# MLP buffer layout on SBUF pieces: paired high/low operand tiles, placement of the down-projection inputs, and the tail that normalises into the next layer

A Trainium2 kernel in Tile, reviewed for correctness before it was run.

## The reference

~~~python
import jax, jax.numpy as jnp
from jax import lax
import numpy as np
D_MODEL = 1024
BATCH = 1
SEQ = 1024
DEPTH = 2
HEAD_DIM = 64
N_HEADS_GDN = D_MODEL // 2 // HEAD_DIM
N_HEADS_RWKV = D_MODEL // 2 // HEAD_DIM
W_GDN = N_HEADS_GDN * HEAD_DIM
W_RWKV = N_HEADS_RWKV * HEAD_DIM
CONV_WIDTH = 4
GDN_CHUNK = 64
RWKV_DECAY_LORA = 64
RWKV_ICLR_LORA = 64
RWKV_GATE_LORA = 128
RWKV_GN_EPS = 64e-5
RWKV_IN = 3 * W_RWKV + RWKV_DECAY_LORA + RWKV_ICLR_LORA + RWKV_GATE_LORA
AB_IN = 4 * W_GDN + 2 * N_HEADS_GDN + RWKV_IN
AB_SPLITS = [3 * W_GDN, 4 * W_GDN, 4 * W_GDN + N_HEADS_GDN, 4 * W_GDN + 2 * N_HEADS_GDN]
RWKV_SPLITS = [W_RWKV, 2 * W_RWKV, 3 * W_RWKV, 3 * W_RWKV + RWKV_DECAY_LORA,
               3 * W_RWKV + RWKV_DECAY_LORA + RWKV_ICLR_LORA]
N_HEADS_RET = 8
RET_KEY_DIM = D_MODEL // N_HEADS_RET
RET_VAL_DIM = 2 * RET_KEY_DIM
W_RET_V = N_HEADS_RET * RET_VAL_DIM
RET_IN = 2 * D_MODEL + 2 * W_RET_V
RET_SPLITS = [D_MODEL, 2 * D_MODEL, 2 * D_MODEL + W_RET_V]
RET_CHUNK = 128
RET_GN_EPS = 1e-6
ROPE_BASE = 10000.0
D_FF = 4 * D_MODEL
RMS_EPS = 1e-6
N_EVEN = (DEPTH + 1) // 2
N_ODD = DEPTH // 2
kernel_name = "hybrid_gdn_rwkv7_retention_block"
def rmsnorm(x, w, eps=RMS_EPS):
    xf = x.astype(jnp.float32)
    return xf * lax.rsqrt(jnp.mean(xf * xf, axis=-1, keepdims=True) + eps) * w.astype(jnp.float32)
def l2norm(x, eps=1e-6):
    return x * lax.rsqrt(jnp.sum(x * x, axis=-1, keepdims=True) + eps)
def head_norm(y, eps):
    mean = jnp.mean(y, axis=-1, keepdims=True)
    var = jnp.mean(jnp.square(y - mean), axis=-1, keepdims=True)
    return (y - mean) * lax.rsqrt(var + eps)
def split_heads(x, n_heads):
    return x.reshape(*x.shape[:-1], n_heads, x.shape[-1] // n_heads)
def causal_depthwise_conv(x, w):
    K, C = w.shape
    return lax.conv_general_dilated(x, w[:, None, :].astype(x.dtype), window_strides=(1,),
                                    padding=[(K - 1, 0)], dimension_numbers=('NWC', 'WIO', 'NWC'),
                                    feature_group_count=C)
def gated_delta_rule(q, k, v, beta, g):
    Bsz, T, H, dk = q.shape
    dv = v.shape[-1]
    C = GDN_CHUNK
    N = T // C
    def chunks(a):
        a = jnp.moveaxis(a, 2, 1)
        return a.reshape(Bsz, H, N, C, *a.shape[3:])
    q, k, v, beta, g = (chunks(a) for a in (q * dk ** -0.5, k, v, beta, g))
    gcum = jnp.cumsum(g, axis=-1)
    causal = jnp.tril(jnp.ones((C, C), dtype=bool))
    strict = jnp.tril(jnp.ones((C, C), dtype=bool), -1)
    decay = jnp.exp(jnp.where(causal, gcum[..., :, None] - gcum[..., None, :], -jnp.inf))
    kb = k * beta[..., None]
    kkT = jnp.einsum('bhncd,bhnsd->bhncs', kb, k) * decay
    a_mat = jnp.where(strict, kkT, 0.0) + jnp.eye(C, dtype=kkT.dtype)
    rhs = jnp.concatenate([v * beta[..., None], kb * jnp.exp(gcum)[..., None]], axis=-1)
    sol = lax.linalg.triangular_solve(a_mat, rhs, left_side=True, lower=True, unit_diagonal=True)
    u, w = sol[..., :dv], sol[..., dv:]
    attn = jnp.einsum('bhncd,bhnsd->bhncs', q, k) * decay
    q_dec = q * jnp.exp(gcum)[..., None]
    k_dec = k * jnp.exp(gcum[..., -1:] - gcum)[..., None]
    blk_decay = jnp.exp(gcum[..., -1])
    def step(S, inp):
        u_c, w_c, attn_c, qd_c, kd_c, bd_c = inp
        v_new = u_c - jnp.einsum('bhck,bhkv->bhcv', w_c, S)
        o = jnp.einsum('bhck,bhkv->bhcv', qd_c, S) + jnp.einsum('bhcs,bhsv->bhcv', attn_c, v_new)
        S = S * bd_c[..., None, None] + jnp.einsum('bhck,bhcv->bhkv', kd_c, v_new)
        return S, o
    xs = tuple(jnp.moveaxis(a, 2, 0) for a in (u, w, attn, q_dec, k_dec, blk_decay))
    _, o = lax.scan(step, jnp.zeros((Bsz, H, dk, dv), jnp.float32), xs)
    o = jnp.moveaxis(o, 0, 2).reshape(Bsz, H, T, dv)
    return jnp.moveaxis(o, 1, 2)
def rwkv7_recurrence(r, w, k, v, kk, a):
    Bsz, T, H, d = r.shape
    def step(S, inp):
        r_t, w_t, k_t, v_t, kk_t, a_t = inp
        sa = jnp.einsum('bhvk,bhk->bhv', S, -kk_t)
        S = (S * w_t[:, :, None, :] + sa[..., None] * (kk_t * a_t)[:, :, None, :]
             + v_t[..., None] * k_t[:, :, None, :])
        return S, jnp.einsum('bhvk,bhk->bhv', S, r_t)
    xs = tuple(jnp.moveaxis(t, 1, 0) for t in (r, w, k, v, kk, a))
    _, y = lax.scan(step, jnp.zeros((Bsz, H, d, d), jnp.float32), xs)
    return jnp.moveaxis(y, 0, 1)
def hybrid_ab_mixer(u, w_in, conv_w, a_log, dt_bias, gdn_norm_w, mu, w0, w2, a0, a2, g2,
                    k_k, k_a, r_k, ln_w, ln_b, w_out):
    Bsz, T, _ = u.shape
    p = u @ w_in
    qkv, z, b_raw, alpha_raw, rp = jnp.split(p, AB_SPLITS, axis=-1)
    qkv = jax.nn.silu(causal_depthwise_conv(qkv, conv_w))
    q, k, v = (split_heads(t, N_HEADS_GDN) for t in jnp.split(qkv, 3, axis=-1))
    q, k = l2norm(q), l2norm(k)
    beta = jax.nn.sigmoid(b_raw)
    g = -jnp.exp(a_log.astype(jnp.float32)) * jax.nn.softplus(alpha_raw + dt_bias)
    o = gated_delta_rule(q, k, v, beta, g)
    o = rmsnorm(o, gdn_norm_w) * jax.nn.silu(split_heads(z, N_HEADS_GDN))
    o_a = o.reshape(Bsz, T, W_GDN)
    prev = jnp.pad(rp, ((0, 0), (1, 0), (0, 0)))[:, :-1]
    xs = rp + (prev - rp) * mu
    r, kr, vr, xw, xa, xg = jnp.split(xs, RWKV_SPLITS, axis=-1)
    w_log = -jax.nn.softplus(-(w0 + jnp.tanh(xw) @ w2)) - 0.5
    w_dec = jnp.exp(-jnp.exp(w_log))
    a = jax.nn.sigmoid(a0 + xa @ a2)
    gate = jax.nn.sigmoid(xg) @ g2
    kk = l2norm(split_heads(kr * k_k, N_HEADS_RWKV))
    kr = kr * (1.0 + (a - 1.0) * k_k * 0.0 + (a - 1.0) * k_a) if False else kr * (1.0 + (a - 1.0) * k_a)
    rh, kh, vh, ah, wh = (split_heads(t, N_HEADS_RWKV) for t in (r, kr, vr, a, w_dec))
    y = rwkv7_recurrence(rh, wh, kh, vh, kk, ah)
    y = head_norm(y, RWKV_GN_EPS).reshape(Bsz, T, W_RWKV) * ln_w + ln_b
    bonus = jnp.sum(rh * kh * r_k, axis=-1, keepdims=True) * vh
    o_b = (y + bonus.reshape(Bsz, T, W_RWKV)) * gate
    return jnp.concatenate([o_a, o_b], axis=-1) @ w_out
def rotary_every_two(x, pos):
    d = x.shape[-1]
    angle = 1.0 / (ROPE_BASE ** jnp.linspace(0.0, 1.0, d // 2, dtype=jnp.float32))
    theta = pos[:, None].astype(jnp.float32) * angle
    cos, sin = jnp.cos(theta)[:, None, :], jnp.sin(theta)[:, None, :]
    x1, x2 = x[..., 0::2], x[..., 1::2]
    return jnp.stack([x1 * cos - x2 * sin, x2 * cos + x1 * sin], axis=-1).reshape(x.shape)
def chunkwise_retention(q, k, v):
    Bsz, T, H, dk = q.shape
    dv = v.shape[-1]
    C = RET_CHUNK
    N = T // C
    log_gamma = jnp.log1p(-jnp.exp2(-5.0 - jnp.arange(H, dtype=jnp.float32)))
    def chunks(a):
        return jnp.moveaxis(a, 2, 1).reshape(Bsz, H, N, C, a.shape[-1])
    q, k, v = chunks(q), chunks(k), chunks(v)
    idx = jnp.arange(C, dtype=jnp.float32)
    rel = idx[:, None] - idx[None, :]
    intra = jnp.where(rel >= 0, jnp.exp(log_gamma[:, None, None] * jnp.maximum(rel, 0.0)), 0.0)
    scores = jnp.einsum('bhncd,bhnsd->bhncs', q, k) * intra[:, None]
    inner = jnp.einsum('bhncs,bhnsv->bhncv', scores, v)
    q_dec = q * jnp.exp(log_gamma[:, None] * (idx + 1.0))[:, None, :, None]
    k_dec = k * jnp.exp(log_gamma[:, None] * (C - 1.0 - idx))[:, None, :, None]
    blk = jnp.exp(log_gamma * C)[:, None, None]
    def step(S, inp):
        qd, kd, vc = inp
        o = jnp.einsum('bhck,bhkv->bhcv', qd, S)
        S = S * blk + jnp.einsum('bhck,bhcv->bhkv', kd, vc)
        return S, o
    xs = tuple(jnp.moveaxis(a, 2, 0) for a in (q_dec, k_dec, v))
    _, cross = lax.scan(step, jnp.zeros((Bsz, H, dk, dv), jnp.float32), xs)
    y = inner + jnp.moveaxis(cross, 0, 2)
    return jnp.moveaxis(y.reshape(Bsz, H, T, dv), 1, 2)
def retention_mixer(u, w_in, gn_w, w_out):
    Bsz, T, _ = u.shape
    q, k, v, g = jnp.split(u @ w_in, RET_SPLITS, axis=-1)
    pos = jnp.arange(T)
    q = rotary_every_two(split_heads(q, N_HEADS_RET), pos)
    k = rotary_every_two(split_heads(k, N_HEADS_RET), pos) * RET_KEY_DIM ** -0.5
    y = chunkwise_retention(q, k, split_heads(v, N_HEADS_RET))
    y = head_norm(y, RET_GN_EPS).reshape(Bsz, T, W_RET_V) * gn_w
    return (jax.nn.silu(g) * y) @ w_out
def setup_inputs(seed: int = 0) -> dict:
    key = jax.random.key(seed)
    ks = jax.random.split(key, 27)
    nrm = lambda k, shape, s: jax.random.normal(k, shape, jnp.float32) * s
    gain = lambda k, shape: 1.0 + 0.02 * jax.random.normal(k, shape, jnp.float32)
    col_scale = jnp.concatenate([jnp.ones((4 * W_GDN + N_HEADS_GDN,), jnp.float32),
                                 0.1 * jnp.ones((N_HEADS_GDN,), jnp.float32),
                                 jnp.ones((RWKV_IN,), jnp.float32)])
    dt = jnp.exp(jax.random.uniform(ks[9], (N_EVEN, N_HEADS_GDN), jnp.float32, np.log(1e-3), np.log(1e-1)))
    w0_base = -6.0 + 5.0 * jnp.linspace(0.0, 1.0, W_RWKV, dtype=jnp.float32) ** 0.85
    return {
        'x': nrm(ks[0], (BATCH, SEQ, D_MODEL), 1.0),
        'norm_mix_pre': gain(ks[1], (DEPTH, D_MODEL)),
        'norm_mix_post': gain(ks[2], (DEPTH, D_MODEL)),
        'norm_mlp_pre': gain(ks[3], (DEPTH, D_MODEL)),
        'norm_mlp_post': gain(ks[4], (DEPTH, D_MODEL)),
        'mlp_w_up': nrm(ks[5], (DEPTH, D_MODEL, D_FF), D_MODEL ** -0.5),
        'mlp_w_down': nrm(ks[6], (DEPTH, D_FF, D_MODEL), D_FF ** -0.5),
        'ab_w_in': nrm(ks[7], (N_EVEN, D_MODEL, AB_IN), D_MODEL ** -0.5) * col_scale,
        'gdn_conv_w': nrm(ks[8], (N_EVEN, CONV_WIDTH, 3 * W_GDN), CONV_WIDTH ** -0.5),
        'gdn_a_log': jnp.log(jax.random.uniform(ks[10], (N_EVEN, N_HEADS_GDN), jnp.float32, 1.0, 16.0)),
        'gdn_dt_bias': dt + jnp.log(-jnp.expm1(-dt)),
        'gdn_norm_w': gain(ks[11], (N_EVEN, HEAD_DIM)),
        'rwkv_mu': jax.random.uniform(ks[12], (N_EVEN, RWKV_IN), jnp.float32),
        'rwkv_w0': w0_base + 0.1 * jax.random.normal(ks[13], (N_EVEN, W_RWKV), jnp.float32),
        'rwkv_w2': nrm(ks[14], (N_EVEN, RWKV_DECAY_LORA, W_RWKV), 0.1 * RWKV_DECAY_LORA ** -0.5),
        'rwkv_a0': nrm(ks[15], (N_EVEN, W_RWKV), 0.1),
        'rwkv_a2': nrm(ks[16], (N_EVEN, RWKV_ICLR_LORA, W_RWKV), 0.1 * RWKV_ICLR_LORA ** -0.5),
        'rwkv_g2': nrm(ks[17], (N_EVEN, RWKV_GATE_LORA, W_RWKV), RWKV_GATE_LORA ** -0.5),
        'rwkv_k_k': 0.85 + 0.1 * jax.random.normal(ks[18], (N_EVEN, W_RWKV), jnp.float32),
        'rwkv_k_a': 1.0 + 0.1 * jax.random.normal(ks[19], (N_EVEN, W_RWKV), jnp.float32),
        'rwkv_r_k': nrm(ks[20], (N_EVEN, N_HEADS_RWKV, HEAD_DIM), 0.1),
        'rwkv_ln_w': gain(ks[21], (N_EVEN, W_RWKV)),
        'rwkv_ln_b': nrm(ks[22], (N_EVEN, W_RWKV), 0.02),
        'ab_w_out': nrm(ks[23], (N_EVEN, W_GDN + W_RWKV, D_MODEL), (W_GDN + W_RWKV) ** -0.5),
        'ret_w_in': nrm(ks[24], (N_ODD, D_MODEL, RET_IN), D_MODEL ** -0.5),
        'ret_gn_w': gain(ks[25], (N_ODD, W_RET_V)),
        'ret_w_out': nrm(ks[26], (N_ODD, W_RET_V, D_MODEL), W_RET_V ** -0.5),
    }
def reference(x, norm_mix_pre, norm_mix_post, norm_mlp_pre, norm_mlp_post, mlp_w_up, mlp_w_down,
              ab_w_in, gdn_conv_w, gdn_a_log, gdn_dt_bias, gdn_norm_w,
              rwkv_mu, rwkv_w0, rwkv_w2, rwkv_a0, rwkv_a2, rwkv_g2, rwkv_k_k, rwkv_k_a, rwkv_r_k,
              rwkv_ln_w, rwkv_ln_b, ab_w_out, ret_w_in, ret_gn_w, ret_w_out):
    h = x.astype(jnp.float32)
    for layer in range(DEPTH):
        j = layer // 2
        u = rmsnorm(h, norm_mix_pre[layer])
        if layer % 2 == 0:
            mix = hybrid_ab_mixer(u, ab_w_in[j], gdn_conv_w[j], gdn_a_log[j], gdn_dt_bias[j], gdn_norm_w[j],
                                  rwkv_mu[j], rwkv_w0[j], rwkv_w2[j], rwkv_a0[j], rwkv_a2[j], rwkv_g2[j],
                                  rwkv_k_k[j], rwkv_k_a[j], rwkv_r_k[j], rwkv_ln_w[j], rwkv_ln_b[j], ab_w_out[j])
        else:
            mix = retention_mixer(u, ret_w_in[j], ret_gn_w[j], ret_w_out[j])
        h = h + rmsnorm(mix, norm_mix_post[layer])
        u = rmsnorm(h, norm_mlp_pre[layer])
        f = jnp.square(jax.nn.relu(u @ mlp_w_up[layer])) @ mlp_w_down[layer]
        h = h + rmsnorm(f, norm_mlp_post[layer])
    return h.astype(x.dtype)
_first_inputs = setup_inputs
def setup_inputs(seed=0):
    import zlib
    import numpy as np
    out = dict(_first_inputs(seed))
    spreads = {}
    factors = {'norm_mlp_pre': 2.851,
     'norm_mlp_post': 2.977,
     'gdn_norm_w': 16.083,
     'rwkv_w2': 8.0,
     'rwkv_ln_w': 18.763,
     'rwkv_ln_b': 15.535,
     'ret_gn_w': 42.088,
     'norm_mix_post': 2.78}
    for name, (base, spread) in spreads.items():
        noise = np.random.default_rng([zlib.crc32(name.encode()), seed]).standard_normal(out[name].shape)
        drawn = base * np.exp(spread * noise) if base else spread * noise
        out[name] = __import__('jax').numpy.asarray(drawn.astype(out[name].dtype))
    for name, factor in factors.items():
        out[name] = (out[name] * factor).astype(out[name].dtype)
    return out
_narrow_inputs = setup_inputs
def setup_inputs(seed=0):
    out = dict(_narrow_inputs(seed))
    wider = {'gdn_norm_w': 3.14, 'rwkv_r_k': 5.6, 'rwkv_ln_w': 3.14, 'ret_gn_w': 5.28}
    for name, times in wider.items():
        mean = out[name].mean()
        out[name] = (mean + times * (out[name] - mean)).astype(out[name].dtype)
    return out
_drawn_inputs = setup_inputs
def setup_inputs(seed=0):
    import zlib
    import numpy as np
    out = dict(_drawn_inputs(seed))
    spreads = {}
    factors = {}
    for name, (base, spread) in spreads.items():
        noise = np.random.default_rng([zlib.crc32(name.encode()), seed]).standard_normal(out[name].shape)
        drawn = base * np.exp(spread * noise) if base else spread * noise
        out[name] = __import__('jax').numpy.asarray(drawn.astype(out[name].dtype))
    for name, factor in factors.items():
        out[name] = (out[name] * factor).astype(out[name].dtype)
    return out
~~~

## The kernel before

This version deadlocked:

~~~text
DeadlockException: Deadlock detected!
Tile piece180_75_10110 (needed by I-10125, InstDMACopy from kernel.py::1180) is waiting for a slot of tag 'piece180' of pool 'sbuf' (bufs=1); all of that tag's slots are held by piece180_45_7684.
Tile piece40_88_10143 (needed by I-10207, InstTensorCopy from kernel.py::1000) is waiting for a slot of tag 'piece40' of pool 'sbuf' (bufs=1); all of that tag's slots are held by piece40_58_7995.
Tile piece140_38_7674 (needed by I-7808, InstTensorTensor from kernel.py::217) is waiting for a slot of tag 'piece140' of pool 'sbuf' (bufs=1); all of that tag's slots are held by piece140_37_7673.
Tile piece156_40_7676 (needed by I-7814, InstTensorTensor from kernel.py::217) is waiting for a slot of tag 'piece156' of pool 'sbuf' (bufs=1); all of that tag's slots are held by piece156_39_7675.
If the tiles on a line above must be live at the same time, raise bufs= for their tag or give some of them another tag.
  line 1584, in kernel: with _tile.TileContext(nc, schedule_with_timeline_sim=True) as tc:
~~~

Parts that the change does not touch are left out, as marked.

~~~python
import math
from contextlib import ExitStack
from itertools import count
import numpy as np
import concourse.bass as bass
import concourse.tile as tile
from concourse import mybir
from concourse._compat import with_exitstack
F32 = mybir.dt.float32
F32R = mybir.dt.float32r
BF16 = mybir.dt.bfloat16
I32 = mybir.dt.int32
U32 = mybir.dt.uint32
AF = mybir.ActivationFunctionType
ALU = mybir.AluOpType
AX = mybir.AxisListType
P = 128
D = 1024
T = 1024
KT = D // P
HT = 512
NCH = HT // P
EPS = 1e-6
SHIFT = 38.0
NH_RET = 8
COUNT = count()
V_MU, V_W0, V_A0, V_KK, V_KA, V_RK, V_LNB, V_LNW, V_CONV, V_GNW, V_RGN = 0, 14, 18, 22, 26, 30, 34, 38, 42, 90, 91
V_N = 107
C_ID, C_U, C_BLK, C_HEAD, C_CEN, C_EYE, C_DEC = 0, 128, 512, 640, 768, 896, 1152
C_QD = C_DEC + NH_RET * P
C_KD = C_QD + NH_RET * P
C_COS = C_KD + NH_RET
C_SIN = C_COS + T
C_ABV = C_SIN + T
C_N = C_ABV + P
PIECES = (0, 8, 16, 24, 32, 36, 40, 48, 56, 64, 72, 80, 88, 96, 104, 112, 120, 128, 136, 140,
          148, 156, 164, 172, 180, 188, 196, 204)
class Region:
# ... lines 39 to 43 left out
    def cut(self, n, dt):
# ... lines 45 to 48 left out
        else:
            lo, hi = next(f for f in self.free if 256 * (f[1] - f[0]) >= n)
            self.free.remove((lo, hi))
            o = [self.pool.tile([P, 256 * (hi - lo)], dt, tag=f"piece{lo}", name=f"piece{lo}_{next(COUNT)}"), dt, 0]
# ... lines 53 to 97 left out
):
    nc = tc.nc
    PE, ACT, DVE, POOL, SP = nc.tensor, nc.scalar, nc.vector, nc.gpsimd, nc.sync
    PSUM = bass.MemoryType.PSUM
    uid = [0]
    def mk(pool, shape, tag, dt=F32, **kw):
# ... lines 104 to 106 left out
        return pool.tile(shape, dt, tag=tag, name=f"{tag}_{uid[0]}", **kw)
    glob = ctx.enter_context(tc.tile_pool(name="glob", bufs=1))
    tiny = ctx.enter_context(tc.tile_pool(name="tiny", bufs=4))
    dram = ctx.enter_context(tc.tile_pool(name="dram", bufs=1, space=bass.MemoryType.DRAM))
    sbuf = ctx.enter_context(tc.tile_pool(name="sbuf", bufs=1))
    psum = ctx.enter_context(tc.tile_pool(name="psum", bufs=1, space=PSUM))
    banks = [mk(psum, [P, HT], f"bank{i}") for i in range(8)]
    def region(*spans):
        return Region(sbuf, *spans)
    def bank_area(*ids):
        return Banks([banks[i] for i in ids]).area(len(ids))
    def rows(ap):
# ... lines 119 to 160 left out
    def rsqrt(s, n):
# ... lines 162 to 171 left out
        return y
    def load_row(pool, ap, n, tag, **kw):
        t = mk(pool, [P, n], tag, **kw)
        SP.dma_start(t, ap.partition_broadcast(P))
        return t
    def rms(xt, junk):
        ss = mk(tiny, [P, 1], "ms")
        ACT.activation(junk, xt, AF.Square, accum_out=ss)
# ... lines 180 to 187 left out
        return r
    def post_norm(nrm, nu, f, res, dst, t, wb, junk):
        xt = mk(nrm, [P, D], "nx")
        SP.dma_start(xt, res[t])
# ... lines 192 to 197 left out
        return xt
    def pre_norm(u, xt, wb, psp, sink):
        r = rms(xt, u)
        DVE.scalar_tensor_tensor(out=u, in0=xt, scalar=r, in1=wb, op0=ALU.mult, op1=ALU.mult)
        yield
        for g in range(2):
# ... lines 204 to 207 left out
            sink(g, ps)
    def pair(pool, name):
        return [[mk(pool, [P, 4, HT], f"{name}{n}{g}", F32R) for g in range(2)] for n in "HL"]
    def tiles(u):
        return [[x[k // 4][:, k % 4, :] for k in range(KT)] for x in u]
    def to_pair(u, t):
        tt = slice(t * P, t * P + P)
        def sink(g, ps):
            ACT.copy(u[0][g][:, :, tt], ps)
            DVE.tensor_tensor(out=u[1][g][:, :, tt], in0=ps, in1=u[0][g][:, :, tt], op=ALU.subtract)
        return sink
    def to_dram(stage, tag, t, **kw):
        s = mk(stage, [P, KT, P], tag, **kw)
        def sink(g, ps):
            ACT.copy(s[:, 4 * g : 4 * g + 4, :], ps)
            if g:
# ... lines 224 to 237 left out
    def layer0(meanwhile):
        with ExitStack() as es:
# ... lines 240 to 309 left out
            drs = es.enter_context(tc.tile_pool(name="l0d", bufs=2, space=bass.MemoryType.DRAM))
# ... lines 311 to 427 left out
            def small(hf, r):
# ... lines 429 to 471 left out
                G = mk(cs, [P, 2, NCH, 8], "G", bufs=1)
# ... lines 473 to 487 left out
            def base_inverse(dm, r):
# ... lines 489 to 494 left out
                X = mk(pp, [P, 8, 32], "X", bufs=2)
# ... lines 496 to 510 left out
                TT = TTs[nb[0] % 3]
# ... lines 512 to 559 left out
            def rwkv_a(p, hf, sm, r):
# ... lines 561 to 563 left out
                L = mk(fm, [P, NCH, P], "L")
                EL = mk(fm, [P, NCH, P], "EL", bufs=1)
                EN = L
# ... lines 567 to 590 left out
                AR = mk(pp, [P, NCH, 2, P], "pA")
                KB = mk(pp, [P, 2, HT], "pB")
# ... lines 593 to 624 left out
                MT = mk(pp, [P, 8, P], "MT", bufs=2)
# ... lines 626 to 638 left out
                KBV = mk(pp, [P, 2, NCH, P], "pC")
# ... lines 640 to 655 left out
            def rwkv_c(p, hf, r):
                par = 0
                S = S_r[p]
                AR, Kt, Bt, KBV, rho = r["AR"], r["Kt"], r["Bt"], r["KBV"], r["rho"]
                TT = r["xx"][1]
                yield from full_inverse(r["MT"], r["xx"], r)
                Y = mk(pp, [P, NCH, P], "YO", bufs=2)
                s = mk(tiny, [P, 8], "hs")
                for j in range(NCH):
                    M3 = []
                    for hd in range(2):
# ... lines 667 to 671 left out
                        M = M3s[hd]
# ... lines 673 to 675 left out
                    V = r["Vc"][:, j, :]
# ... lines 677 to 686 left out
                    R = mk(cs, [P, P], "R%d" % par, bufs=1)
# ... lines 688 to 693 left out
                    U = mk(cs, [P, P], "U%d" % par, bufs=1)
# ... lines 695 to 745 left out
            def gdn_a(p, hf, sm, r):
# ... lines 747 to 772 left out
                def squares(a):
# ... lines 774 to 778 left out
                    )
                kf = yield from conv(4 + p, hf, "x", steps(decays))
                yield
                def key1():
                    silu2(kf)
                    ACT.activation(sq, kf, AF.Square)
                def key2():
                    squares(0)
                    ACT.copy(Ktm, to_tm(kf))
                vf = yield from conv(8 + p, hf, "x", steps(key1, key2))
                yield
                vt = []
                def value1():
                    silu2(vf)
                qf = yield from conv(p, hf, "x", steps(value1))
                yield
                cq = mk(pp, [P, 8], "cq")
# ... lines 796 to 798 left out
                VK = mk(pp, [P, 2, NCH, P], "pC")
# ... lines 800 to 803 left out
                def query2():
# ... lines 805 to 812 left out
                    for hd in range(2):
                        POOL.tensor_tensor(out=Dts[hd], in0=Dts[hd], in1=bc(v8(coef)[:, :, hd], P), op=ALU.mult)
                ps = yield from project(1536 + P * p, steps(query1, query2))
                z = mk(pp, [P, HT], "gz", bufs=2)
                ACT.activation(z, ps, AF.Tanh, scale=0.5)
                DVE.scalar_tensor_tensor(out=z, in0=z, scalar=1.0, in1=ps, op0=ALU.add, op1=ALU.mult)
                yield
                MT = mk(pp, [P, 8, P], "MT", bufs=2)
                AT = mk(pp, [P, 8, P], "pB")
                for dst, f in ((MT, kf), (AT, qf)):
                    for hd in range(2):
                        hr = slice(64 * hd, 64 * hd + 64)
                        ps = mk(psb, [P, NCH, P], "ab")
                        for j in range(NCH):
                            sl = slice(j * P, j * P + P)
                            mm(ps[:, j, :], kf[hr, sl], f[hr, sl], True, True)
                        DVE.tensor_tensor(out=dst[:, 4 * hd : 4 * hd + 4], in0=ps, in1=Dts[hd], op=ALU.mult)
                        yield
                    if dst is MT:
                        r["dm"] = base_load(MT)
                kq = mk(pp, [P, 2, NCH, P], "pA")
# ... lines 834 to 840 left out
            def gdn_c(p, hf, r):
                par = 1
                S = S_g[p]
                z = r["z"]
                TT = r["xx"][1]
                yield from full_inverse(r["MT"], r["xx"], r)
                O = mk(pp, [P, NCH, P], "YO", bufs=2)
                s = mk(tiny, [P, 8], "hs")
                for j in range(NCH):
                    first, final = hf == 0 and j == 0, hf == 1 and j == NCH - 1
                    R = mk(cs, [P, P], "R%d" % par, bufs=1)
                    if first:
# ... lines 853 to 863 left out
                    W = mk(cs, [P, P], "U%d" % par, bufs=1)
                    ACT.copy(W, ps)
                    yield
                    if not final:
                        ps = mk(psc, [P, P], "cb")
                        mm(ps, r["Kd"][:, j, :], W, True, True)
                    po = mk(psc, [P, P], "cb")
                    if not first:
                        mm(po, r["qE"][:, j, :], S, True, False)
                    for hd in range(0 if final else 2):
# ... lines 874 to 910 left out
            def stage_a(kind, p, hf, r):
                if kind == 0 and p == 0:
                    if hf:
                        ug = pair(up, "u")
                        for k in range(KT):
                            raw = mk(fm, [P, HT], "x", bufs=4)
# ... lines 917 to 919 left out
                        us[:] = tiles(ug)
                    yield from small(hf, sms[hf])
                yield from (gdn_a if kind else rwkv_a)(p, hf, sms[hf], r)
            def stage_b(kind, p, hf, r):
                yield from base_inverse(r["dm"], r)
            def stage_c(kind, p, hf, r):
                yield from (gdn_c if kind else rwkv_c)(p, hf, r)
            def weave(units, stages, waits, keep):
                def may(k, i):
                    if k == 1:
                        return i == 0 or "xx" in units[i - 1][3]
                    return k == 0 or i - 2 in ended and (i == 0 or "inv" in units[i - 1][3])
                live, ended, n, free, now = [], set(range(-9, 0)), 0, True, 0.0
                while live or n < len(units):
                    if free and n < len(units) and n - keep in ended and (n < 2 or "go" in units[n - 2][3]):
                        live.append([now, 0, n, stages[0](*units[n])])
                        n, free = n + 1, False
# ... lines 937 to 943 left out
                    now += spent[0] - before
                    if wait is not gen:
                        t[0] = now + (waits[k] if wait is None else wait)
                        continue
# ... lines 948 to 956 left out
            for hf in range(2):
                yg = pair(up, "u")
                yH, yL = tiles(yg)
                for k in (k for ks in order for k in ks):
# ... lines 961 to 979 left out
                for c in range(2):
                    pss = [mk(*((psj, [P, HT], "pj") if t % 2 else (psb, [P, HT], "ab"))) for t in range(4)]
                    if hf and c:
                        weight_area(40, 72)
                        ws = [(ks, weights(ks, c)) for ks in order]
                        meanwhile()
                        for t, ps in enumerate(pss):
                            for ks, w in ws:
                                part(ps, t, ks, w)
                            put(ps, t, c)
                            meanwhile()
                    else:
                        for ks in order:
                            w = weights(ks, c)
                            for t, ps in enumerate(pss):
                                part(ps, t, ks, w)
                        for t, ps in enumerate(pss):
                            put(ps, t, c)
    def split_in(area, shape, src, tag, eng=DVE):
        hi, lo = mk(area, shape, tag + "H", F32R), mk(area, shape, tag + "L", F32R)
        ACT.copy(hi, src)
        eng.tensor_tensor(out=lo, in0=src, in1=hi, op=ALU.subtract)
        return hi, lo
    def post_norm_in(nrm, f, res, dst, t, wb, junk):
        xt = mk(nrm, [P, D], "nx")
        SP.dma_start(xt, res[t])
        r = rms(f, junk)
        POOL.tensor_tensor(out=f, in0=f, in1=wb, op=ALU.mult)
        DVE.scalar_tensor_tensor(out=xt, in0=f, scalar=r, in1=xt, op0=ALU.mult, op1=ALU.add)
        SP.dma_start(dst[t], xt)
        return xt
    def mlp(layer, res, mid, dst, late=()):
        if True:
            b11, b21 = ([mk(region((a, a + 16)).area(), [P, 4, HT], f"b{n}{i}", F32R) for i in "HL"]
                        for a, n in ((140, 11), (156, 21)))
            if layer:
                wrow, nrm, tmp = region((24, 32)).area(2), region((32, 40)).area(2), region((172, 180)).area()
                nfa = None
                at = dict(t1=104, t2=120, t3=40, b22=56, t4=88)
                ring, keep = region((180, 204)).area(6), region((16, 24)).area(2)
                late_r = region((72, 80)).area(4)
            else:
                wrow, nrm, tmp = region((32, 40)).area(2), region((180, 188)).area(2), region((24, 32)).area()
                nfa = region((172, 180)).area(2)
                at = dict(t1=104, t2=120, t3=188, b22=72, t4=88)
                ring, keep = region((40, 72)).area(8), region((16, 24)).area(2)
                late_r = region((172, 180)).area(4)
            raws = region((0, 16)).area(2)
            tp = region((136, 140)).area(1)
            psx = bank_area(7, 6, 5, 4)
            psn = bank_area(3, 2)
            ug = [[b11[i], b21[i]] for i in range(2)]
            ops = {"b11": b11, "b21": b21}
            if layer:
                load_u(ug, 0)
            w1 = load_row(wrow, norms[4 * layer + 1], D, "wrow")
            w2 = load_row(wrow, norms[4 * layer + 2], D, "wrow")
            def combine(t):
                tt = slice(t % 4 * P, t % 4 * P + P)
                sh = [P, 4, P]
                if "t1" not in ops:
                    for n, a in at.items():
                        ops[n] = [mk(region((a, a + 16)).area(), [P, 4, HT], f"{n}{i}", F32R) for i in "HL"]
                ts = {}
                def put(n, src, eng):
                    hi, lo = (x[:, :, tt] for x in ops[n])
                    ACT.copy(hi, src)
                    eng.tensor_tensor(out=lo, in0=src, in1=hi, op=ALU.subtract)
                def sink(g, ps):
                    if g == 0:
                        ts["b12"] = mk(tp, sh, "b12")
                        ts["t1"] = mk(tmp, sh, "t1")
                        ACT.copy(ts["b12"], ps)
                        DVE.tensor_tensor(out=ts["t1"], in0=ps, in1=b11[0][:, :, tt], op=ALU.subtract)
                        DVE.tensor_tensor(out=ts["t1"], in0=ts["t1"], in1=b11[1][:, :, tt], op=ALU.subtract)
                        put("t1", ts["t1"], DVE)
                        return
                    for n in ("t2", "t3", "t4"):
                        ts[n] = mk(tmp, sh, n)
                    DVE.tensor_tensor(out=ts["t2"], in0=ps, in1=ts["t1"], op=ALU.subtract)
                    DVE.tensor_tensor(out=ts["t3"], in0=ps, in1=ts["b12"], op=ALU.subtract)
                    put("b22", ps, DVE)
                    put("t2", ts["t2"], DVE)
                    POOL.tensor_tensor(out=ts["t4"], in0=b21[0][:, :, tt], in1=ts["t2"], op=ALU.subtract)
                    put("t3", ts["t3"], POOL)
                    POOL.tensor_tensor(out=ts["t4"], in0=ts["t4"], in1=b21[1][:, :, tt], op=ALU.add)
                    put("t4", ts["t4"], POOL)
                return sink
            def normed(t):
                if layer:
                    f = late[t - 4]
                else:
                    f = mk(nfa, [P, D], "nf")
                    SP.dma_start(f, fd[t])
                junk = mk(tp, [P, HT], "junk").bitcast(BF16)
                xt = post_norm_in(nrm, f, res, mid, t, w1, junk)
                yield
                yield from pre_norm(f, xt, w2, (psx if t < 4 else psn, "pd"),
                                    to_pair(ug, t) if t < 4 else combine(t))
            run = [normed(t) for t in range(8)]
            if layer:
                steps = ((), (4,), (5, 4), (6, 5), (7, 6))
            else:
                steps = ((0, 1, 0, 2, 1, 3, 2), (0, 3), (1,), (2, 4), (3, 5, 4))
            for ts in steps:
                for t in ts:
                    next(run[t], None)
                yield
            def quads(p):
                raw = mk(raws, [P, KT, 2 * P], "raw")
                SP.dma_start(raw, mlp_w_up[layer][:, 2 * P * p : 2 * P * (p + 1)].rearrange("(k p) c -> p k c", p=P))
                return {f"a{f + 1}{k + 1}": raw[:, 4 * k : 4 * k + 4, P * f : P * f + P] for f in range(2) for k in range(2)}
            def operand(src, eng=DVE):
                return split_in(ring, [P, 4, P], src, "op", eng)
            def product(ps, w, u, start, stop):
                for k in range(4):
                    PE.matmul(ps, w[0][:, k, :], u[0][:, k, :], start=start and k == 0, stop=False, skip_group_check=True)
                    PE.matmul(ps, w[0][:, k, :], u[1][:, k, :], start=False, stop=False, skip_group_check=True)
                    PE.matmul(ps, w[1][:, k, :], u[0][:, k, :], start=False, stop=stop and k == 3, skip_group_check=True)
            psu = bank_area(0, 1, 4, 5, 6, 7, 2, 3)
            hd = hds
            def store(p, f, t, r):
                POOL.tensor_tensor(out=r, in0=r, in1=r, op=ALU.mult)
                SP.dma_start(hd[p // 4][f, t][:, p % 4, :], r)
            def first_part(p, q, w11, w12, rs):
                b1 = mk(psu, [P, HT], "pu")
                product(b1, w11, b11, True, False)
                x1 = mk(keep, [P, HT], "x1")
                ACT.copy(x1, b1)
                return b1, x1
            def second_part(p, b1, w12, rs):
                product(b1, w12, b21, False, True)
                r = mk(rs, [P, HT], "r")
                ACT.activation(r, b1, AF.Relu)
                store(p, 0, 0, r)
            begun = []
            for p in range(2):
                q = quads(p)
                begun.append((q, operand(q["a11"]), operand(q["a12"])))
            if layer == 0:
                for t in (6, 5, 4, 7, 6, 5, 7, 6, 7, 7):
                    next(run[t], None)
            else:
                for t in (7, 6, 5, 4, 7, 6, 5, 7, 6, 7):
                    next(run[t], None)
            parts = [first_part(p, begun[p][0], begun[p][1], begun[p][2], keep) for p in range(2)]
            for p in range(2):
# ... lines 1127 to 1129 left out
            for p in range(16):
# ... lines 1131 to 1133 left out
                else:
                    q = quads(p)
                    b1, x1 = first_part(p, q, operand(q["a11"]), None, late_r)
                S = mk(sums, [P, 4, 4, P], "S")
                POOL.tensor_tensor(out=S[:, 0], in0=q["a21"], in1=q["a22"], op=ALU.add)
                POOL.tensor_tensor(out=S[:, 1], in0=S[:, 0], in1=q["a11"], op=ALU.subtract)
                POOL.tensor_tensor(out=S[:, 2], in0=q["a11"], in1=q["a21"], op=ALU.subtract)
                POOL.tensor_tensor(out=S[:, 3], in0=q["a12"], in1=S[:, 1], op=ALU.subtract)
                b6 = mk(psu, [P, HT], "pu")
                product(b6, operand(S[:, 1]), ops["t2"], True, True)
                u2 = mk(us_, [P, HT], "u2")
                DVE.tensor_tensor(out=u2, in0=x1, in1=b6, op=ALU.add)
                b7 = mk(psu, [P, HT], "pu")
                product(b7, operand(S[:, 2]), ops["t3"], True, False)
                u3 = mk(us_, [P, HT], "u3")
                DVE.tensor_tensor(out=u3, in0=u2, in1=b7, op=ALU.add)
                b5 = mk(psu, [P, HT], "pu")
                product(b5, operand(S[:, 0]), ops["t1"], True, False)
                r22 = mk(late_r, [P, HT], "r")
                DVE.tensor_tensor(out=r22, in0=u3, in1=b5, op=ALU.add)
                ACT.activation(r22, r22, AF.Relu)
                store(p, 1, 1, r22)
                if p >= 2:
                    second_part(p, b1, operand(q["a12"]), late_r)
                product(b7, operand(q["a22"]), ops["t4"], False, True)
                r21 = mk(late_r, [P, HT], "r")
                DVE.tensor_tensor(out=r21, in0=u2, in1=b7, op=ALU.add)
                ACT.activation(r21, r21, AF.Relu)
                store(p, 1, 0, r21)
                product(b5, operand(S[:, 3]), ops["b22"], False, True)
                r12 = mk(late_r, [P, HT], "r")
                DVE.tensor_tensor(out=r12, in0=u2, in1=b5, op=ALU.add)
                ACT.activation(r12, r12, AF.Relu)
                store(p, 0, 1, r12)
            place = dict(a11=0, a21=8, b22=140, b12=148, a12=188, b11=196, a22=172, b21=180)
            raw = {n: mk(region((a, a + 8)).area(), [P, 4, HT], n) for n, a in place.items()}
            def fetch(c, *names):
                for n in names:
                    i, j = int(n[1]) - 1, int(n[2]) - 1
                    for s in range(2):
                        if n[0] == "a":
                            src = hd[c][j, i][:, 2 * s : 2 * s + 2, :]
                        else:
                            r0 = 2 * P * (4 * c + 2 * s)
                            src = mlp_w_down[layer][r0 : r0 + 4 * P, HT * j : HT * j + HT].rearrange(
                                "(q f p) d -> f p q d", f=2, p=P)[i]
                        SP.dma_start(raw[n][:, 2 * s : 2 * s + 2, :], src)
            fetch(0, "a11", "a21", "b22", "b12", "b11", "a22", "a12", "b21")
            half = region((24, 32)).area(1)
            ring = region((104, 136), (40, 56)).area(3)
            fp = region((72, 104)).area()
            facc = [mk(fp, [P, D], f"fa{t}") for t in range(8)]
            single = {n: mk(region((a, a + 8)).area(), [P, 4, HT], f"acc{n}") for n, a in ((7, 16), (6, 56), (1, 64))}
            acc = {
                **{n: [x[:, t, :] for t in range(4)] for n, x in single.items()},
                2: [facc[t][:, 0:HT] for t in range(4)], 3: [facc[t][:, HT:D] for t in range(4)],
                4: [facc[t + 4][:, 0:HT] for t in range(4)], 5: [facc[t + 4][:, HT:D] for t in range(4)],
            }
            psd = bank_area(0, 1, 2, 3, 4, 5, 6, 7)
            sh = [P, 2, HT]
            def plus(eng, out, a, b, op=ALU.add):
                eng.tensor_tensor(out=out, in0=a, in1=b, op=op)
            def prepare(n, s, v):
                v = {k: x[:, 2 * s : 2 * s + 2, :] for k, x in raw.items()}
                if n == 7:
                    a, b = mk(half, sh, "s3"), mk(half, sh, "t3")
                    plus(POOL, a, v["a11"], v["a21"], ALU.subtract)
                    plus(POOL, b, v["b22"], v["b12"], ALU.subtract)
                elif n == 5:
                    a, b = v["a21"], v["b12"]
                    plus(POOL, a, a, v["a22"])
                    plus(POOL, b, b, v["b11"], ALU.subtract)
                elif n == 6:
                    a, b = v["a21"], v["b12"]
                    plus(POOL, a, a, v["a11"], ALU.subtract)
                    plus(POOL, b, v["b22"], b, ALU.subtract)
                elif n == 3:
                    a, b = v["a12"], v["b22"]
                    plus(POOL, a, a, v["a21"], ALU.subtract)
                elif n == 4:
                    a, b = v["a22"], v["b12"]
                    plus(POOL, b, b, v["b21"], ALU.subtract)
                else:
                    a, b = (v["a11"], v["b11"]) if n == 1 else (v["a12"], v["b21"])
                return split_in(ring, sh, a, "a"), split_in(ring, sh, b, "b")
            def flush(n, c, t, ps):
                a = acc[n][t]
                if c == 0:
                    ACT.copy(a, ps)
                elif c == 3 and n == 4:
                    plus(DVE, a, a, ps, ALU.subtract)
                else:
                    plus(DVE, a, a, ps)
            def combined(n):
                for t in range(4):
                    v = {k: x[t] for k, x in acc.items()}
                    if n == 7:
                        plus(POOL, v[4], v[7], v[4], ALU.subtract)
                    elif n == 1:
                        plus(POOL, v[2], v[2], v[1])
                    elif n == 5:
                        plus(POOL, v[3], v[3], v[5])
                        plus(POOL, v[5], v[5], v[7])
                    elif n == 6:
                        plus(DVE, v[1], v[1], v[6])
                        plus(DVE, v[3], v[3], v[1])
                        plus(DVE, v[4], v[4], v[1])
                        plus(POOL, v[5], v[5], v[1])
            frees = {5: ("b11",), 6: ("a11",), 3: ("a21", "b22", "a12"), 4: ("b12", "a22", "b21")}
            order = (7, 1, 5, 6, 2, 3, 4)
            run = []
            def end(t):
                for i in range(t, max(t - 3, -1), -1):
                    next(run[i], None)
            for c in range(4):
                for n in order:
                    pss = [mk(psd, [P, HT], "pd") for _ in range(4)]
                    lastn = c == 3 and n in (3, 4)
                    if c == 3 and n == 3:
                        ugn = pair(region((140, 172)).area(), "u") if layer == 0 else None
                        nrm, rowa = region((0, 8)).area(2), region((8, 16)).area(2)
                        stp, jk = region((16, 24)).area(2), region((136, 140)).area(1)
                        w1 = load_row(rowa, norms[4 * layer + 3], D, "wrow")
                        if layer == 0:
                            w2 = load_row(rowa, norms[4], D, "wrow")
                        pst = bank_area(0, 1, 2, 3)
                        def finish(t):
                            junk = mk(jk, [P, HT], "junk").bitcast(BF16)
                            xt = post_norm_in(nrm, facc[t], mid, dst, t, w1, junk)
                            yield
                            if layer == 0:
                                sink = to_pair(ugn, t) if t < 4 else to_dram(stp, "st", t, bufs=2)
                                yield from pre_norm(facc[t], xt, w2, (pst, "tr"), sink)
                        run.extend(finish(t) for t in range(8))
                    for s in range(2):
                        a, b = prepare(n, s, raw)
                        if s and n in frees and c < 3:
                            fetch(c + 1, *frees[n])
                        for t in range(4):
                            tt = slice(t * P, t * P + P)
                            for q in range(2):
                                PE.matmul(pss[t], a[0][:, q, tt], b[0][:, q, :], start=s == 0 and q == 0, stop=False)
                                PE.matmul(pss[t], a[1][:, q, tt], b[0][:, q, :], start=False, stop=False)
                                PE.matmul(pss[t], a[0][:, q, tt], b[1][:, q, :], start=False, stop=s == 1 and q == 1)
                            if s:
                                flush(n, c, t, pss[t])
                                if lastn:
                                    end(t + (4 if n == 4 else 0))
                    if c == 3:
                        combined(n)
            return ugn, [run[i] for i in (7, 6, 7)]
    def layer1(ug, behind, late, meanwhile):
        if True:
            rest, early = region((72, 136)), region((40, 72))
            yp, Yp, sp = region((0, 24)).area(3), region((24, 32)).area(2), region((136, 140)).area(1)
            wp[0] = region((32, 40)).area(2)
            weight_area(172, 204)
            cp, tp = early.area(1), early.area(2)
            fp, hp = rest.area(1), rest.area(2)
            f = [mk(fp, [P, D], f"rf{t}") for t in range(4)]
            late.extend(f)
            psj, psc, pst = bank_area(4, 5, 6), bank_area(1, 2, 3), bank_area(7, 0)
            us = tiles(ug)
            tabs = {}
            def load_table(c, n, pool=None, off=0):
                tabs[c] = mk(pool or cp, [P, n], f"tab{c}")
                SP.dma_start(tabs[c], cst[:, c + off : c + off + n])
# ... lines 1301 to 1305 left out
            S = [mk(fp, [P, 256], f"S{h}") for h in range(NH_RET)]
# ... lines 1307 to 1329 left out
            def output(h, group, by_token=False):
# ... lines 1331 to 1353 left out
                else:
                    for cq in range(4):
                        w = weights(cq)
                        for t in range(4):
                            part(t, cq, w)
            def normed(nrm, w1, w2, t):
                xt = post_norm(nrm, nrm, f[t], h2, h3, t, w1, None)
                yield
                yield from pre_norm(f[t], xt, w2, (pst, "tr"), to_dram(nrm, "st", t, bufs=2))
            pend, steps = [], []
            def step():
                for gen in steps.pop(0) if steps else ():
                    next(gen, None)
            for hf in range(2):
# ... lines 1368 to 1370 left out
                for h in range(NH_RET):
# ... lines 1372 to 1387 left out
                    POOL.tensor_tensor(out=qd[1], in0=t, in1=qd[0], op=ALU.subtract)
                    pt = mk(pst, [P, NCH, P], "tr")
                    nk = NCH - hf
                    for j in range(nk):
# ... lines 1392 to 1402 left out
                    for t2 in range(2):
                        ps = mk(psj, [P, 2, 256], "pj")
                        for t1 in range(2):
                            t = 2 * t2 + t1
                            tt = slice(t * P, t * P + P)
                            for kk in range(KT):
                                wh, wl = ws[kk // 4]
                                mm(ps[:, t1, :], us[0][kk][:, tt], wh[:, kk % 4, :], kk == 0, False)
                                mm(ps[:, t1, :], us[1][kk][:, tt], wh[:, kk % 4, :], False, False)
                                mm(ps[:, t1, :], us[0][kk][:, tt], wl[:, kk % 4, :], False, kk == KT - 1)
                        split_act(v[0][:, 2 * t2 : 2 * t2 + 2, :], v[1][:, 2 * t2 : 2 * t2 + 2, :], ps)
                        step()
# ... lines 1415 to 1431 left out
                    Y = mk(Yp, [P, NCH, 256], "Y")
                    st = mk(tiny, [P, NCH, 2], "st")
                    for j in range(NCH):
                        py = mk(psc, [P, 256], "pc")
                        first, last = hf == 0 and j == 0, hf == 1 and j == NCH - 1
                        mm3(py, sc, v, j, True, first)
                        if not first:
                            sp_ = [mk(sp, [P, 256], f"S{i}", F32R) for i in "HL"]
                            split_act(*sp_, S[h])
                            mm3(py, qd, [a.unsqueeze(1) for a in sp_], j, False, True)
                        ACT.copy(Y[:, j, :], py)
                        b = mk(tiny, [P, 6], "bn")
                        DVE.bn_stats(out=b, in_=Y[:, j, :])
                        DVE.bn_aggr(out=st[:, j, :], in_=b)
                        if last:
                            continue
# ... lines 1448 to 1455 left out
                    var = mk(tiny, [P, NCH], "var")
                    DVE.tensor_scalar(out=var, in0=st[:, :, 1], scalar1=EPS, scalar2=None, op0=ALU.add)
                    rs = rsqrt(var, NCH)
                    for j in range(NCH):
                        DVE.tensor_scalar(
                            out=Y[:, j, :], in0=Y[:, j, :], scalar1=st[:, j, 0:1], scalar2=rs[:, j : j + 1],
                            op0=ALU.subtract, op1=ALU.mult,
                        )
                    if group and pend:
                        output(*pend.pop())
                    if (hf, h) == (1, 0):
# ... lines 1467 to 1469 left out
                    for a in range(2):
                        pt = mk(pst, [P, NCH, P], "tr")
                        for j in range(NCH):
                            PE.transpose(pt[:, j, :], Y[:, j, P * a : P * a + P], ident)
# ... lines 1474 to 1487 left out
                if hf == 0:
                    nrm = region((0, 24)).area(1)
                    w1, w2 = (load_row(nrm, norms[4 + i], D, "wrow", bufs=2) for i in (1, 2))
                    run = [normed(nrm, w1, w2, t) for t in range(4)]
                    steps = [[run[i] for i in range(n - 2, n + 1) if 0 <= i < 4] for n in range(6)]
    m = mlp(0, rows(x), h1, h2)
    layer0(lambda: next(m, None))
# ... lines 1495 to 1499 left out
_ANGLE = (
# ... lines 1501 to 1512 left out
def _constants():
# ... lines 1514 to 1517 left out
    c[:, C_U + P : C_U + 3 * P] = np.tile(idx[:, None] <= idx[None, :], 2)
# ... lines 1519 to 1541 left out
def _layout(i):
    a = {k: np.asarray(v) for k, v in i.items()}
    norms = np.stack([a[n][layer] for layer in range(2)
                      for n in ("norm_mix_pre", "norm_mix_post", "norm_mlp_pre", "norm_mlp_post")])
    cols = [a["rwkv_mu"][0], a["rwkv_w0"][0], a["rwkv_a0"][0], a["rwkv_k_k"][0], a["rwkv_k_a"][0],
# ... lines 1547 to 1570 left out
def kernel(**inputs):
# ... lines 1572 to 1576 left out
    for name, a in _layout(inputs).items():
        a = np.ascontiguousarray(a)
        arrays[f"in_{name}_dram"] = a
        args.append(
            nc.dram_tensor(f"in_{name}_dram", a.shape, mybir.dt.from_np(a.dtype), kind="ExternalInput").ap()
        )
    args.append(nc.dram_tensor("out_0_dram", (T, D), F32, kind="ExternalOutput").ap())
# ... lines 1584 to 1588 left out
~~~

## The change

The change gives each high/low operand pair one shared region, so its two halves land in two different SBUF pieces instead of competing for one. The combination operands are created only when the first combined transpose needs them. The raw down-projection blocks move to pieces whose up-projection tenants are finished. The final normalisation buffers are set up after the last reads of the pieces they take over, so the MLP tail can overlap the last two products.

~~~diff
--- before.py
+++ after.py
@@ -1009,10 +1009,10 @@
         SP.dma_start(dst[t], xt)
         return xt
     def mlp(layer, res, mid, dst, late=()):
         if True:
-            b11, b21 = ([mk(region((a, a + 16)).area(), [P, 4, HT], f"b{n}{i}", F32R) for i in "HL"]
-                        for a, n in ((140, 11), (156, 21)))
+            bs = [region((a, a + 16)).area() for a in (140, 156)]
+            b11, b21 = ([mk(a, [P, 4, HT], f"b{i}", F32R) for i in "HL"] for a in bs)
             if layer:
                 wrow, nrm, tmp = region((24, 32)).area(2), region((32, 40)).area(2), region((172, 180)).area()
                 nfa = None
                 at = dict(t1=104, t2=120, t3=40, b22=56, t4=88)
@@ -1036,17 +1036,18 @@
             w2 = load_row(wrow, norms[4 * layer + 2], D, "wrow")
             def combine(t):
                 tt = slice(t % 4 * P, t % 4 * P + P)
                 sh = [P, 4, P]
-                if "t1" not in ops:
-                    for n, a in at.items():
-                        ops[n] = [mk(region((a, a + 16)).area(), [P, 4, HT], f"{n}{i}", F32R) for i in "HL"]
                 ts = {}
                 def put(n, src, eng):
                     hi, lo = (x[:, :, tt] for x in ops[n])
                     ACT.copy(hi, src)
                     eng.tensor_tensor(out=lo, in0=src, in1=hi, op=ALU.subtract)
                 def sink(g, ps):
+                    if "t1" not in ops:
+                        for n, a in at.items():
+                            area = region((a, a + 16)).area()
+                            ops[n] = [mk(area, [P, 4, HT], f"{n}{i}", F32R) for i in "HL"]
                     if g == 0:
                         ts["b12"] = mk(tp, sh, "b12")
                         ts["t1"] = mk(tmp, sh, "t1")
                         ACT.copy(ts["b12"], ps)
@@ -1164,9 +1165,9 @@
                 r12 = mk(late_r, [P, HT], "r")
                 DVE.tensor_tensor(out=r12, in0=u2, in1=b5, op=ALU.add)
                 ACT.activation(r12, r12, AF.Relu)
                 store(p, 0, 1, r12)
-            place = dict(a11=0, a21=8, b22=140, b12=148, a12=188, b11=196, a22=172, b21=180)
+            place = dict(a11=140, a21=148, b22=0, b12=8, a12=164, b11=156, a22=172, b21=180)
             raw = {n: mk(region((a, a + 8)).area(), [P, 4, HT], n) for n, a in place.items()}
             def fetch(c, *names):
                 for n in names:
                     i, j = int(n[1]) - 1, int(n[2]) - 1
@@ -1248,26 +1249,26 @@
             for c in range(4):
                 for n in order:
                     pss = [mk(psd, [P, HT], "pd") for _ in range(4)]
                     lastn = c == 3 and n in (3, 4)
-                    if c == 3 and n == 3:
-                        ugn = pair(region((140, 172)).area(), "u") if layer == 0 else None
-                        nrm, rowa = region((0, 8)).area(2), region((8, 16)).area(2)
-                        stp, jk = region((16, 24)).area(2), region((136, 140)).area(1)
-                        w1 = load_row(rowa, norms[4 * layer + 3], D, "wrow")
-                        if layer == 0:
-                            w2 = load_row(rowa, norms[4], D, "wrow")
-                        pst = bank_area(0, 1, 2, 3)
-                        def finish(t):
-                            junk = mk(jk, [P, HT], "junk").bitcast(BF16)
-                            xt = post_norm_in(nrm, facc[t], mid, dst, t, w1, junk)
-                            yield
-                            if layer == 0:
-                                sink = to_pair(ugn, t) if t < 4 else to_dram(stp, "st", t, bufs=2)
-                                yield from pre_norm(facc[t], xt, w2, (pst, "tr"), sink)
-                        run.extend(finish(t) for t in range(8))
                     for s in range(2):
                         a, b = prepare(n, s, raw)
+                        if c == 3 and n == 3 and s:
+                            ugn = pair(region((140, 172)).area(), "u") if layer == 0 else None
+                            nrm, rowa = region((16, 24)).area(2), region((0, 8)).area(2)
+                            stp, jk = region((24, 32)).area(2), region((136, 140)).area(1)
+                            w1 = load_row(rowa, norms[4 * layer + 3], D, "wrow")
+                            if layer == 0:
+                                w2 = load_row(rowa, norms[4], D, "wrow")
+                            pst = bank_area(0, 1, 2, 3)
+                            def finish(t):
+                                junk = mk(jk, [P, HT], "junk").bitcast(BF16)
+                                xt = post_norm_in(nrm, facc[t], mid, dst, t, w1, junk)
+                                yield
+                                if layer == 0:
+                                    sink = to_pair(ugn, t) if t < 4 else to_dram(stp, "st", t, bufs=2)
+                                    yield from pre_norm(facc[t], xt, w2, (pst, "tr"), sink)
+                            run.extend(finish(t) for t in range(8))
                         if s and n in frees and c < 3:
                             fetch(c + 1, *frees[n])
                         for t in range(4):
                             tt = slice(t * P, t * P + P)
~~~

## The check

The check is the build for the chip, then a run in the instruction-level simulator with its race detector on. The run must end, and the outputs must be finite and agree with the reference within bounds. The ways it can end:

A. it passes
B. a data race: two accesses to the same memory (SBUF, PSUM or DRAM) that nothing orders, a PSUM bank conflict among them
C. a semaphore race: a wait that different increments can meet, or an increment or clear that is not ordered with a wait and can change what the wait sees
D. deadlock or hang: instructions wait on each other for ever, whether the build finds the cycle, the simulator stops, or the run times out
E. NaN or inf turns up in an output or on the way
F. wrong values: finite, but they differ from the reference by more than the check allows
G. a read of memory that was never written or still holds another tile's data, or an access out of bounds
H. the build refuses the kernel: no space, an operand or instruction that the hardware rules do not allow, or a check of the builder such as low-precision accumulation
I. the chip stops the program with an error

## The review, before the run

**Cause of the old deadlock.** `mk(region((a, a + 16)).area(), ...) for i in "HL"` built a new region per half, so H and L both opened piece 140 (and 156) with bufs=1. The new `bs` list shares one area per pair, so b11 takes 140/148 and b21 takes 156/164. The `at` operands had the same fault and get the same cure inside `sink`. Closed.

**Down-phase slots.** With one buffer per piece tag, a cycle needs an access to an old tile after the first write of its successor in code order.
- a11/a21 (140/148) and b11/a12 (156/164) replace the up-phase b11/b21 pairs, last read by `first_part` and `second_part` at p=15. Safe.
- b22/b12 (0/8) replace `raws`, last read at p=15. Safe.
- The tail block now runs after `prepare(3, 1, raw)` of c=3. By then a11, a21, b11, a12 and b22 have all been copied into the ring, so `ugn` (140–172) and `rowa` (0–8) are free.
- `nrm` (16–24) follows acc7, last read in `combined(5)`. `stp` (24–32) follows `half`, used only by n=7.
- n=4 still needs a22 (172), b12 (8) and b21 (180). None is taken over.

**PSUM.** Group 26 (c=3, n=3) uses banks 0–3 and group 27 uses banks 4–7. The tail's `pst` transposes on banks 0/1 start in `end(2)`, after flushes 0–2. Those on banks 2/3 start in `end(3)`. The mid-group reads of b5 and b7 are tracked by Tile, and the Trainium skill's PSUM page allows a synchronised read of a partial sum.

**Algebra.** The Winograd forms check out in both phases. t4 is stored negated and accumulated. `flush` subtracts for n=4 at c=3, after `combined(7)` has flipped the sign.

**Leftover generators.** `behind` (7, 6, 7) still touches facc[6..7], w2, xt and `stp` while layer 1 starts. `stp` now lies in layer 1's `Yp` piece 24. It is safe only if these steps precede the first Y write, and that code is not shown. This is a residual deadlock risk.

**Least trusted: the `nf` ring in layer 0's `normed`.** `nfa = region((172, 180)).area(2)` holds two [P, D] fp32 buffers of 4 KiB each, which fills the piece. The piece counters in the deadlock message fit areas that hand out fixed views: 46–57 are exactly the ten `at` tiles and the two `raws` pieces, with none opened when `nf` wraps. So nothing in the slot machinery protects a view that is still live when its ring wraps.

The buffer `f` is live over all three steps of a generator. Step 1 loads it and runs `post_norm_in`. Step 2 writes u into it (`pre_norm(f, xt, w2, ...)`, `out=u`). Step 3 transposes it.

The first schedule entry is `(0, 1, 0, 2, 1, 3, 2)`:
- run 0 step 1 takes slot 0 and run 1 step 1 takes slot 1;
- run 0 step 2 leaves u0 in slot 0;
- run 2 step 1 takes slot 0 again, and its `SP.dma_start(f, fd[t])` overwrites u0;
- run 3 step 1 likewise overwrites u1 in slot 1, and run 2 step 2 puts u2 in slot 0.

Only then does `(0, 3)` run step 3 of run 0. It transposes slot 0, which holds u2. Token tile 0 therefore receives u2, and tile 1 receives u3.

Later, `(6, 5, 4, 7, 6, 5, ...)` loads f6 over u4 before run 4's step 3, and f7 over u5 before run 5's. The schedule needs four `nf` buffers and has two.

All these accesses are ordered inside one tile, so neither the race detector nor the stale-tile check objects. Half the MLP's token tiles get finite but wrong inputs. The `nx` ring of two is enough, because xt dies at step 2. In layer 1, `late` and `facc` give each token tile its own buffer.

Chances: A 0.08, B 0.03, C 0.01, D 0.17, E 0.02, F 0.63, G 0.03, H 0.02, I 0.01.

Forecast: F

## The result

The version gave wrong values.

~~~text
output 0 (1, 1024, 1024): relative error 7.629e-01 (under 2e-2 is asked for); farthest at (0, 47, 908): 24.581493377685547 for -3.8456435203552246
~~~

## The repair

A later version passed the same check. Against the failing version:

~~~diff
--- before.py
+++ after.py
@@ -1075,19 +1075,19 @@
                 junk = mk(tp, [P, HT], "junk").bitcast(BF16)
                 xt = post_norm_in(nrm, f, res, mid, t, w1, junk)
                 yield
                 yield from pre_norm(f, xt, w2, (psx if t < 4 else psn, "pd"),
                                     to_pair(ug, t) if t < 4 else combine(t))
             run = [normed(t) for t in range(8)]
             if layer:
                 steps = ((), (4,), (5, 4), (6, 5), (7, 6))
             else:
-                steps = ((0, 1, 0, 2, 1, 3, 2), (0, 3), (1,), (2, 4), (3, 5, 4))
+                steps = ((0, 1, 0, 0, 2, 1), (1, 3, 2), (2, 4, 3), (3, 5), (4, 5))
             for ts in steps:
                 for t in ts:
                     next(run[t], None)
                 yield
             def quads(p):
                 raw = mk(raws, [P, KT, 2 * P], "raw")
                 SP.dma_start(raw, mlp_w_up[layer][:, 2 * P * p : 2 * P * (p + 1)].rearrange("(k p) c -> p k c", p=P))
                 return {f"a{f + 1}{k + 1}": raw[:, 4 * k : 4 * k + 4, P * f : P * f + P] for f in range(2) for k in range(2)}
             def operand(src, eng=DVE):
@@ -1112,19 +1112,19 @@
                 product(b1, w12, b21, False, True)
                 r = mk(rs, [P, HT], "r")
                 ACT.activation(r, b1, AF.Relu)
                 store(p, 0, 0, r)
             begun = []
             for p in range(2):
                 q = quads(p)
                 begun.append((q, operand(q["a11"]), operand(q["a12"])))
             if layer == 0:
-                for t in (6, 5, 4, 7, 6, 5, 7, 6, 7, 7):
+                for t in (4, 6, 5, 7, 6, 6, 7, 7):
                     next(run[t], None)
             else:
                 for t in (7, 6, 5, 4, 7, 6, 5, 7, 6, 7):
                     next(run[t], None)
             parts = [first_part(p, begun[p][0], begun[p][1], begun[p][2], keep) for p in range(2)]
             for p in range(2):
                 second_part(p, parts[p][0], begun[p][2], keep)
             sums = region((24, 32)).area()
             us_ = region((32, 40)).area(2)
~~~

## Which parts matter

Each of these was run through the same check:

- only the part of the repair at lines 1084 to 1084 (from `steps = ((0, 1, 0, 2, 1, 3, 2), (0, 3), (1,), (2, 4), (3, 5, 4))`) of the failing version: gave wrong values ("output 0 (1, 1024, 1024): relative error 3.764e-01 (under 2e-2 is asked for); farthest at (0, 629, 963): -9.326240539550781 for 17.8819522857666")
- only the part of the repair at lines 1121 to 1121 (from `for t in (6, 5, 4, 7, 6, 5, 7, 6, 7, 7):`) of the failing version: read memory that it had not written, or went out of bounds ("RuntimeError: Attempt to read data for sbuf tensor piece104_52_8002 (id: 216) accessed memory that's potentially conflicting with /   - piece104_20_486 (line 52, id: 55)")

## Why

The fault is in layer 0's MLP front. It lies between the ring `nfa = region((172, 180)).area(2)` and the two lists that step the `normed` generators. The change under review touches neither, and both stand in the earlier version, which stopped at the build with a deadlock.

Piece 172 has 8 × 256 = 2048 words per partition, so it holds two [P, D] fp32 views. Even runs get slot 0 and odd runs get slot 1. A run needs its view over three steps:
- Step 1 loads `f` and multiplies it by `w1`.
- Step 2 writes the normalised u into `f`.
- Step 3 transposes `f` into the operands.

The order of `((0, 1, 0, 2, 1, 3, 2), (0, 3), (1,), ...)` is:
- Run 0 step 1 fills slot 0, run 1 step 1 fills slot 1, and run 0 step 2 leaves u0 in slot 0.
- Run 2 step 1 loads f2 over u0. Run 1 step 2 leaves u1 in slot 1, and run 3 step 1 loads f3 over u1.
- Run 2 step 2 puts u2 in slot 0. Run 0 step 3 then transposes u2 into tile 0's columns.
- Run 3 step 2 puts u3 in slot 1. Run 1 step 3 then transposes u3 into tile 1's columns.

The second list, `(6, 5, 4, 7, 6, 5, 7, 6, 7, 7)`, repeats the pattern. Run 6 step 1 overwrites u4 before run 4 step 3, and run 7 step 1 overwrites u5 before run 5 step 3. In each case step 2 of the overwriting run has not happened yet, so tiles 4 and 5 receive unnormalised f6·w1 and f7·w1.

Tiles 0, 1, 4 and 5 of layer 0's MLP input are therefore wrong. The residual written to `mid` in step 1 is right. The farthest element is at token 47, which is in tile 0. Every access follows program order inside one pool tile, so no checker objects.

Both changed lines of the repair are needed, and they cure the fault. With `((0, 1, 0, 0, 2, 1), (1, 3, 2), (2, 4, 3), (3, 5), (4, 5))` followed by `(4, 6, 5, 7, 6, 6, 7, 7)`, run n+2 takes its first step only after run n has taken its third. Two views are then enough.

The partial runs confirm this count.

With line 1084 alone, runs 0 to 3 are right and runs 4 and 5 enter the old second list with two steps done. Run 6 step 1 still overwrites u4, but run 5 now takes its third step before run 7 loads. Of layer 0's MLP input, only tile 4 (tokens 512 to 639) is wrong. The error falls from 7.629e-01 to 3.764e-01, and the farthest token is 629.

With line 1121 alone, run 5 enters with one step done and the new list steps it once more. Its third step never happens, so columns 128 to 255 of the combination operands stay unwritten. Region 104 is `t1`'s, and the refused read of `piece104_52_8002` is of bytes last held by `piece104_20_486`. This is a by-product of splitting the repair, not a second fault.

The new `bs` regions, the lazy `ops`, `place` and the moved tail stay as they are in the passing version, so they have nothing to do with the wrong values. Giving `nfa` four views should also work if space for them can be found (not run).

The body of `Region.area` is left out, so that the ring wraps onto the same views is inferred from the results. In the loop as printed, the product that reads `t2` comes before the one that reads `t1`; why the message names a piece of `t1` is not settled.

## On a chip

The fault would do the same harm on a chip: the overwrite and the late transpose are properly ordered, so four of layer 0's eight MLP input tiles would be wrong with no error raised. This rests on the code's program order and on the simulator's finite wrong values; no chip run is shown.

## The review in hindsight

The review named the cause and the letter. The deciding step was to list the lifetime of `f` ("live over all three steps of a generator") and then walk `(0, 1, 0, 2, 1, 3, 2)` against a ring of two. It did this although the diff does not touch the line.

Its claim that "nothing in the slot machinery protects a view that is still live when its ring wraps" was drawn from the piece counters in the old deadlock message. The result bears it out.

There is one small gap. For runs 4 and 5 it stopped at the overwrite. One more step would have shown that what is transposed there is f6·w1 and f7·w1 before normalisation, a different error from tiles 0 and 1, which get another tile's valid u.

The weight on D rested on `stp` in piece 24 against layer 1's `Yp`. The passing version keeps that placement, so the risk did not materialise.

## What to carry to other kernels

When generators share a ring of n buffers, list the steps over which each buffer is live, and walk the schedule to see that the run which takes a buffer next does so after the last step in which the earlier run uses it. Do this also for lines a change leaves alone when the version before it never got past the build, because a deadlock can hide a fault that was already there.

If several lists step the same generators, add up each generator's steps across all of them. Changing one list alone here left a tile overwritten in one run and a final step missing in the other.
